# RMSNorm plus SiLU rewrite: uneven row blocks packed into four large SBUF slots, loads moved to the sync queue and stores to the scalar queue, per-block compute in one routine

A Trainium2 kernel in Tile, reviewed for correctness before it was run.

## The reference

~~~python
import numpy as np
def setup_inputs():
    batch, seq_len, hidden = 8, 1024, 2048
    return {
        "x": np.random.randn(batch, seq_len, hidden).astype(np.float32),
        "gamma": np.random.randn(hidden).astype(np.float32),
        "eps": np.float32(1e-5),
    }
def reference(x: np.ndarray, gamma: np.ndarray, eps: np.float32) -> np.ndarray:
    rms = np.sqrt(np.mean(x ** 2, axis=-1, keepdims=True) + eps)
    out = gamma * x / rms
    return (out * (1 / (1 + np.exp(-out)))).astype(np.float32)
import numpy as _np_drawn
_drawn = setup_inputs
def setup_inputs():
    _np_drawn.random.seed(199216027)
    return _drawn()
~~~

## The kernel before

This version passed the check below.

~~~python
from contextlib import ExitStack
import concourse.bass as bass
import concourse.tile as tile
from concourse import bass_utils, mybir
from concourse._compat import with_exitstack
ACT = mybir.ActivationFunctionType
ALU = mybir.AluOpType
@with_exitstack
def kernel_body(
    ctx: ExitStack,
    tc: tile.TileContext,
    x: bass.AP,
    gamma: bass.AP,
    eps: bass.AP,
    out: bass.AP,
):
    nc = tc.nc
    P = nc.NUM_PARTITIONS
    f32 = mybir.dt.float32
    x2 = x.flatten_outer_dims()
    o2 = out.flatten_outer_dims()
    n, d = x2.shape
    J = 4
    BUFS = 6
    nblk = n // (P * J)
    xb = x2.rearrange("(b p j) d -> b p (j d)", p=P, j=J)
    ob = o2.rearrange("(b p j) d -> b p (j d)", p=P, j=J)
    singles = ctx.enter_context(tc.tile_pool(name="singles", bufs=1))
    pool = ctx.enter_context(tc.tile_pool(name="pool", bufs=BUFS))
    small = ctx.enter_context(tc.tile_pool(name="small", bufs=2))
    psum = ctx.enter_context(tc.tile_pool(name="psum", bufs=1, space=bass.MemoryType.PSUM))
    Q = 4
    w = d // Q
    g = singles.tile([P, d], f32)
    eps_t = singles.tile([P, 1], f32)
    ones = singles.tile([P, P], f32)
    junk_a = psum.tile([P, d], f32, name="junk_a")
    junk_v = psum.tile([P, d], f32, name="junk_v")
    blocks, sss, rmss, rstds = {}, {}, {}, {}
    def load(b):
        xt = pool.tile([P, J * d], f32, name="xt")
        nc.scalar.dma_start(out=xt, in_=xb[b])
        blocks[b] = xt
    def row(b, j):
        return blocks[b][:, j * d:(j + 1) * d]
    def squares_scalar(b, loads=()):
        sss[b] = small.tile([P, J], f32, name="ss")
        for j in range(share(b)):
            nc.scalar.activation(out=junk_a, in_=row(b, j), func=ACT.Square,
                                 accum_out=sss[b][:, j:j + 1])
            if j == 0:
                for s in loads:
                    load(s)
    def squares_vector(b):
        for j in range(share(b), J):
            nc.vector.tensor_tensor_reduce(
                out=junk_v, in0=row(b, j), in1=row(b, j), scale=1.0, scalar=0.0,
                op0=ALU.mult, op1=ALU.add, accum_out=sss[b][:, j:j + 1])
    def share(b):
        return 1 if 4 <= b <= 12 and b % 2 == 0 else 2
    def root(b):
        rms = small.tile([P, J], f32, name="rms")
        nc.scalar.activation(out=rms, in_=sss.pop(b), func=ACT.Sqrt, scale=1.0 / d, bias=eps_t)
        rmss[b] = rms
    def invert(b):
        rstd = small.tile([P, J], f32, name="rstd")
        nc.vector.reciprocal(out=rstd, in_=rmss.pop(b))
        rstds[b] = rstd
    def multiply(b):
        for j in range(J):
            nc.vector.scalar_tensor_tensor(out=row(b, j), in0=row(b, j), scalar=rstds[b][:, j:j + 1],
                                           in1=g, op0=ALU.mult, op1=ALU.mult)
    def silu(b):
        for h in range(0, J, 2):
            cols = slice(h * d, (h + 2) * d)
            nc.scalar.activation(out=blocks[b][:, cols], in_=blocks[b][:, cols], func=ACT.Silu)
        store(b)
    def store(b):
        nc.sync.dma_start(out=ob[b], in_=blocks[b])
    with tc.manual_schedule():
        load(0)
        nc.vector.memset(ones, 1.0)
        nc.vector.memset(eps_t, float(eps))
        nc.scalar.activation(out=junk_a[:, 0:1], in_=ones[:, 0:1], func=ACT.Square)
        nc.sync.dma_start(out=g[0:1, :], in_=bass.AP(tensor=gamma.tensor, offset=gamma.offset, ap=[[d, 1], [1, d]]))
        for c in range(Q):
            cols = slice(c * w, (c + 1) * w)
            nc.tensor.matmul(junk_v[:, cols], ones[0:1, :], g[0:1, cols], start=True, stop=True)
        load(1)
        nc.vector.tensor_copy(out=g, in_=junk_v)
        nc.scalar.copy(out=junk_a[:, 0:1], in_=junk_v[:, d - 1:d])
        for b in range(2, BUFS):
            load(b)
        last = nblk - 1
        SOON = 3
        squares_scalar(0)
        squares_vector(0)
        root(0)
        invert(0)
        for b in range(last):
            loads = [b + 3] if BUFS <= b + 3 < nblk else []
            if b < SOON:
                multiply(b)
                squares_scalar(b + 1, loads)
                silu(b)
                squares_vector(b + 1)
                root(b + 1)
            elif b < last - 1:
                squares_scalar(b + 1, loads)
                squares_vector(b + 1)
                root(b + 1)
                multiply(b)
                silu(b)
            else:
                multiply(b)
                squares_scalar(b + 1)
                silu(b)
                squares_vector(b + 1)
                root(b + 1)
            if b + 1 < last:
                invert(b + 1)
        for j in range(J):
            if j == J // 2:
                invert(last)
            nc.vector.tensor_mul(out=row(last, j), in0=row(last, j), in1=g)
        for j in range(J):
            nc.scalar.activation(out=row(last, j), in_=row(last, j), func=ACT.Silu,
                                 scale=rstds[last][:, j:j + 1])
        store(last)
_INS = ['x', 'gamma', 'eps']
_OUTS = [((8, 1024, 2048), 'float32')]
_NUMBERS = {'eps': 9.999999747378752e-06}
def kernel(**inputs):
    import numpy as _np
    import concourse.bacc as _bacc
    import concourse.tile as _tile
    from concourse import mybir as _mybir
    from concourse.bass_utils import run_bass_kernel_spmd as _run
    nc = _bacc.Bacc("TRN2", target_bir_lowering=False, num_devices=1)
    arrays, args = {}, []
    for name in _INS:
        if name in _NUMBERS:
            args.append(_NUMBERS[name])
            continue
        a = _np.ascontiguousarray(inputs[name])
        if a.dtype.kind in "iu":
            a = a.astype(_np.int64)
        arrays[f"in_{name}_dram"] = a
        args.append(nc.dram_tensor(f"in_{name}_dram", a.shape, _mybir.dt.from_np(a.dtype), kind="ExternalInput").ap())
    for i, (shape, dtype) in enumerate(_OUTS):
        dt = _mybir.dt.from_np(_np.dtype(dtype))
        args.append(nc.dram_tensor(f"out_{i}_dram", shape, dt, kind="ExternalOutput").ap())
    with _tile.TileContext(nc) as tc:
        kernel_body(tc, *args)
    r = _run(nc, [arrays], core_ids=[0])
    got = tuple(r.results[0][f"out_{i}_dram"] for i in range(len(_OUTS)))
    return got[0]
~~~

## The change

The kernel replaces sixteen uniform four-row blocks in six slots with a table of fillings: a small two-row block and a four-row block first, then nine six-row blocks, then a four-row block, over four slots of six rows. Small blocks at the two ends shorten ramp-up and tail, while large DMAs carry the middle. Loads go out on the sync queue and stores on the scalar queue right after the SiLU that produces them. The first blocks and the last one multiply by gamma first and fold the reciprocal RMS into the SiLU scale, so that the vector engine need not wait for the square root before row 0's multiply.

~~~diff
--- before.py
+++ after.py
@@ -4,8 +4,23 @@
 from concourse import bass_utils, mybir
 from concourse._compat import with_exitstack
 ACT = mybir.ActivationFunctionType
 ALU = mybir.AluOpType
+FILLINGS = [
+    [(2, 2), (4, 4)],
+    [(6, 6)],
+    [(6, 6)],
+    [(6, 6)],
+    [(6, 6)],
+    [(6, 6)],
+    [(6, 6)],
+    [(6, 6)],
+    [(6, 6)],
+    [(6, 6)],
+    [(4, 4)],
+]
+SLOTS = 4
+SCALED = (0, 1, 2, 11)
 @with_exitstack
 def kernel_body(
     ctx: ExitStack,
     tc: tile.TileContext,
@@ -19,115 +34,99 @@
     f32 = mybir.dt.float32
     x2 = x.flatten_outer_dims()
     o2 = out.flatten_outer_dims()
     n, d = x2.shape
-    J = 4
-    BUFS = 6
-    nblk = n // (P * J)
-    xb = x2.rearrange("(b p j) d -> b p (j d)", p=P, j=J)
-    ob = o2.rearrange("(b p j) d -> b p (j d)", p=P, j=J)
+    ROWS = max(sum(j for j, _ in f) for f in FILLINGS)
+    assert sum(j for f in FILLINGS for j, _ in f) * P == n
     singles = ctx.enter_context(tc.tile_pool(name="singles", bufs=1))
-    pool = ctx.enter_context(tc.tile_pool(name="pool", bufs=BUFS))
-    small = ctx.enter_context(tc.tile_pool(name="small", bufs=2))
+    pool = ctx.enter_context(tc.tile_pool(name="pool", bufs=SLOTS))
+    small = ctx.enter_context(tc.tile_pool(name="small", bufs=3))
     psum = ctx.enter_context(tc.tile_pool(name="psum", bufs=1, space=bass.MemoryType.PSUM))
     Q = 4
     w = d // Q
     g = singles.tile([P, d], f32)
     eps_t = singles.tile([P, 1], f32)
     ones = singles.tile([P, P], f32)
     junk_a = psum.tile([P, d], f32, name="junk_a")
     junk_v = psum.tile([P, d], f32, name="junk_v")
-    blocks, sss, rmss, rstds = {}, {}, {}, {}
-    def load(b):
-        xt = pool.tile([P, J * d], f32, name="xt")
-        nc.scalar.dma_start(out=xt, in_=xb[b])
-        blocks[b] = xt
-    def row(b, j):
-        return blocks[b][:, j * d:(j + 1) * d]
-    def squares_scalar(b, loads=()):
-        sss[b] = small.tile([P, J], f32, name="ss")
-        for j in range(share(b)):
-            nc.scalar.activation(out=junk_a, in_=row(b, j), func=ACT.Square,
-                                 accum_out=sss[b][:, j:j + 1])
-            if j == 0:
-                for s in loads:
-                    load(s)
-    def squares_vector(b):
-        for j in range(share(b), J):
+    class Block:
+        pass
+    fillings, at, number = [], 0, 0
+    for f in FILLINGS:
+        blocks, r = [], 0
+        for j, per_store in f:
+            b = Block()
+            b.rows, b.per_store, b.offset, b.number = j, per_store, r, number
+            number += 1
+            b.x = x2[at:at + j * P, :].rearrange("(p j) d -> p (j d)", p=P, j=j)
+            b.out = o2[at:at + j * P, :].rearrange("(p j) d -> p (j d)", p=P, j=j)
+            blocks.append(b)
+            r += j
+            at += j * P
+        fillings.append(blocks)
+    def load(b, slot):
+        b.slot = slot
+        nc.sync.dma_start(out=rows(b, 0, b.rows), in_=b.x)
+    def fill(k):
+        slot = pool.tile([P, ROWS * d], f32, name="xt")
+        for b in fillings[k]:
+            load(b, slot)
+    def rows(b, j, k=1):
+        return b.slot[:, (b.offset + j) * d:(b.offset + j + k) * d]
+    def compute(b):
+        J = b.rows
+        half = J // 2
+        ss = small.tile([P, ROWS], f32, name="ss")
+        rms = small.tile([P, ROWS], f32, name="rms")
+        rstd = small.tile([P, ROWS], f32, name="rstd")
+        for j in range(half):
             nc.vector.tensor_tensor_reduce(
-                out=junk_v, in0=row(b, j), in1=row(b, j), scale=1.0, scalar=0.0,
-                op0=ALU.mult, op1=ALU.add, accum_out=sss[b][:, j:j + 1])
-    def share(b):
-        return 1 if 4 <= b <= 12 and b % 2 == 0 else 2
-    def root(b):
-        rms = small.tile([P, J], f32, name="rms")
-        nc.scalar.activation(out=rms, in_=sss.pop(b), func=ACT.Sqrt, scale=1.0 / d, bias=eps_t)
-        rmss[b] = rms
-    def invert(b):
-        rstd = small.tile([P, J], f32, name="rstd")
-        nc.vector.reciprocal(out=rstd, in_=rmss.pop(b))
-        rstds[b] = rstd
-    def multiply(b):
+                out=junk_v, in0=rows(b, j), in1=rows(b, j), scale=1.0, scalar=0.0,
+                op0=ALU.mult, op1=ALU.add, accum_out=ss[:, j:j + 1])
+        for j in range(half, J):
+            nc.scalar.activation(out=junk_a, in_=rows(b, j), func=ACT.Square,
+                                 accum_out=ss[:, j:j + 1])
+        nc.scalar.activation(out=rms[:, 0:J], in_=ss[:, 0:J], func=ACT.Sqrt, scale=1.0 / d, bias=eps_t)
+        scaled = b.number in SCALED
         for j in range(J):
-            nc.vector.scalar_tensor_tensor(out=row(b, j), in0=row(b, j), scalar=rstds[b][:, j:j + 1],
-                                           in1=g, op0=ALU.mult, op1=ALU.mult)
-    def silu(b):
-        for h in range(0, J, 2):
-            cols = slice(h * d, (h + 2) * d)
-            nc.scalar.activation(out=blocks[b][:, cols], in_=blocks[b][:, cols], func=ACT.Silu)
-        store(b)
-    def store(b):
-        nc.sync.dma_start(out=ob[b], in_=blocks[b])
+            if j == (1 if scaled else 0):
+                nc.vector.reciprocal(out=rstd[:, 0:J], in_=rms[:, 0:J])
+            if scaled:
+                nc.vector.tensor_mul(out=rows(b, j), in0=rows(b, j), in1=g)
+            else:
+                nc.vector.scalar_tensor_tensor(out=rows(b, j), in0=rows(b, j), scalar=rstd[:, j:j + 1],
+                                               in1=g, op0=ALU.mult, op1=ALU.mult)
+        step = 1 if scaled else 2
+        for j in range(0, J, step):
+            if scaled:
+                nc.scalar.activation(out=rows(b, j), in_=rows(b, j), func=ACT.Silu,
+                                     scale=rstd[:, j:j + 1])
+            else:
+                nc.scalar.activation(out=rows(b, j, 2), in_=rows(b, j, 2), func=ACT.Silu)
+            k = b.per_store
+            if (j + step) % k == 0:
+                first = j + step - k
+                nc.scalar.dma_start(out=b.out[:, first * d:(first + k) * d], in_=rows(b, first, k))
     with tc.manual_schedule():
-        load(0)
+        slot = pool.tile([P, ROWS * d], f32, name="xt")
+        load(fillings[0][0], slot)
         nc.vector.memset(ones, 1.0)
         nc.vector.memset(eps_t, float(eps))
+        nc.scalar.dma_start(out=g[0:1, :], in_=bass.AP(tensor=gamma.tensor, offset=gamma.offset, ap=[[d, 1], [1, d]]))
         nc.scalar.activation(out=junk_a[:, 0:1], in_=ones[:, 0:1], func=ACT.Square)
-        nc.sync.dma_start(out=g[0:1, :], in_=bass.AP(tensor=gamma.tensor, offset=gamma.offset, ap=[[d, 1], [1, d]]))
         for c in range(Q):
             cols = slice(c * w, (c + 1) * w)
             nc.tensor.matmul(junk_v[:, cols], ones[0:1, :], g[0:1, cols], start=True, stop=True)
-        load(1)
+        for b in fillings[0][1:]:
+            load(b, slot)
         nc.vector.tensor_copy(out=g, in_=junk_v)
-        nc.scalar.copy(out=junk_a[:, 0:1], in_=junk_v[:, d - 1:d])
-        for b in range(2, BUFS):
-            load(b)
-        last = nblk - 1
-        SOON = 3
-        squares_scalar(0)
-        squares_vector(0)
-        root(0)
-        invert(0)
-        for b in range(last):
-            loads = [b + 3] if BUFS <= b + 3 < nblk else []
-            if b < SOON:
-                multiply(b)
-                squares_scalar(b + 1, loads)
-                silu(b)
-                squares_vector(b + 1)
-                root(b + 1)
-            elif b < last - 1:
-                squares_scalar(b + 1, loads)
-                squares_vector(b + 1)
-                root(b + 1)
-                multiply(b)
-                silu(b)
-            else:
-                multiply(b)
-                squares_scalar(b + 1)
-                silu(b)
-                squares_vector(b + 1)
-                root(b + 1)
-            if b + 1 < last:
-                invert(b + 1)
-        for j in range(J):
-            if j == J // 2:
-                invert(last)
-            nc.vector.tensor_mul(out=row(last, j), in0=row(last, j), in1=g)
-        for j in range(J):
-            nc.scalar.activation(out=row(last, j), in_=row(last, j), func=ACT.Silu,
-                                 scale=rstds[last][:, j:j + 1])
-        store(last)
+        for k in range(1, SLOTS):
+            fill(k)
+        for k in range(len(fillings)):
+            for b in fillings[k]:
+                compute(b)
+            if k + SLOTS < len(fillings):
+                fill(k + SLOTS)
 _INS = ['x', 'gamma', 'eps']
 _OUTS = [((8, 1024, 2048), 'float32')]
 _NUMBERS = {'eps': 9.999999747378752e-06}
 def kernel(**inputs):
~~~

## The check

The check is the build for the chip, then a run in the instruction-level simulator with its race detector on. The run must end, and the outputs must be finite and agree with the reference within bounds. The ways it can end:

A. it passes
B. a data race: two accesses to the same memory (SBUF, PSUM or DRAM) that nothing orders, a PSUM bank conflict among them
C. a semaphore race: a wait that different increments can meet, or an increment or clear that is not ordered with a wait and can change what the wait sees
D. deadlock or hang: instructions wait on each other for ever, whether the build finds the cycle, the simulator stops, or the run times out
E. NaN or inf turns up in an output or on the way
F. wrong values: finite, but they differ from the reference by more than the check allows
G. a read of memory that was never written or still holds another tile's data, or an access out of bounds
H. the build refuses the kernel: no space, an operand or instruction that the hardware rules do not allow, or a check of the builder such as low-precision accumulation
I. the chip stops the program with an error

## The review, before the run

**Row coverage.** `FILLINGS` holds 2+4, nine times 6, and 4, which is 64 rows per partition. 64 × 128 = 8192 = 8 × 1024, so the assert holds. `at` advances by `j * P`, so the DRAM ranges are disjoint. Each `"(p j) d -> p (j d)"` view is contiguous per partition and is used identically for `b.x` and `b.out`. There are twelve blocks, numbered 0 to 11, and `SCALED` names 0, 1, 2 and 11.

**SBUF space.** A slot is 6 × 2048 × 4 = 49152 B, and four slots take 196608 B, the same as the old 6 × 32 KiB. `g` adds 8192, `ones` 512, `eps_t` 32 padded, and nine small slots 288. The total is about 205632 B, against roughly 208 KiB (212992 B) usable. Both `xt` allocations use the same variable name and the same `name`, so they share one tag.

**PSUM.** `junk_a` and `junk_v` take four banks each, eight in all, unchanged. After the start-up, `junk_a` belongs to ScalarE and `junk_v` to VectorE. PE writes `junk_v` before `tensor_copy(out=g, in_=junk_v)` reads it, and the first `tensor_tensor_reduce` follows on the same engine. The removed `nc.scalar.copy(out=junk_a[:, 0:1], in_=junk_v[:, d - 1:d])` fed nothing; it only delayed ScalarE's later loads.

**Slot reuse.** This is the place that deserves the least trust. `fill(k + SLOTS)` is traced after every `compute(b)` of filling k, so all accessors of the old tile precede the new first write. Filling 0 has two blocks in one tile, and the load of filling 4 must wait for both stores; both are traced earlier. The `b.slot` references outlive their use, but the old `blocks` dictionary did the same. Fills are 0, 1–3, then 4–10 for k = 0..6: eleven in total, each made once.

**Deadlock.** Sync carries only loads. A load waits on a store that sits on the scalar queue, and that store waits on SiLU, which waits on VectorE. No store waits on a later load. Within a block the chain is vector squares, scalar squares, `Sqrt`, reciprocal, multiplies, SiLU, store. In the scaled path only row 0's `tensor_mul` precedes the reciprocal, and VectorE itself squared that row. Every edge points forward in the manual order.

**Stores from the producing engine.** `nc.scalar.dma_start` reads what ScalarE has just written. Queue order alone would not make that safe, but Tile treats the sequencer and the engine as separate processors and emits the completion wait.

**Store arithmetic.** Block 0 has step 1 and k = 2, so it stores at j = 1 with `first` = 0. Blocks 1 and 11 store at j = 3. Block 2 has step 1 and k = 6, so it stores at j = 5. Unscaled blocks have step 2 and store at j = 4, after SiLU on pairs 0, 2 and 4. Each block is stored exactly once, after its last SiLU.

**Uninitialised columns.** `ss`, `rms` and `rstd` are six wide, but only `0:J` is read. Vector writes columns `0:half` and scalar `half:J`, so all are covered for J = 2, 4 and 6. The reciprocal runs at j = 1 or j = 0, before any reader of `rstd`. The last slot is filled to four rows and only those four are read.

**Small pool.** There are three tags with three slots each. The tiles are local to one block, and their last readers precede the next blocks' needs in trace order.

**Gamma broadcast.** The K = 1 matmul on `ones[0:1, :]` is unchanged. Moving the gamma load to the scalar queue leaves its dependency on the matmul intact. `tensor_copy` overwrites `g` only after the matmuls that read it.

**Operands and numerics.** Data are fp32 throughout. A 48 KiB run per partition is below 64 KiB. Scaled blocks compute silu(rstd·(x·g)), equal to the reference up to rounding and already used for the old last block. `scale=1.0 / d` with bias `eps_t` gives the mean plus eps.

Chances: A 93%, B 1.5%, C 0.5%, D 1.5%, E 0.5%, F 1%, G 0.5%, H 1.3%, I 0.2%.

Forecast: A.

## The result

The version passed the check. It also gave the right result on a Trainium2 chip.

## Why

The version passed the check and was right on a Trainium2 chip. No variant of this version with a part left out was run, so each slip below is reasoning from the code and was not run.

**Slot reuse.** There are eleven fillings and `SLOTS = 4`. Fillings 0 to 3 are loaded before the main loop. Trip k then traces every `compute(b)` of filling k and only afterwards `fill(k + SLOTS)`.

The new tile's first write therefore comes after every reader and writer of the tile it replaces, and Tile orders that load behind the earlier stores. For filling 4 that means the stores of both blocks of filling 0, since the two share one tile.

If `fill(k + SLOTS)` stood before the `compute` loop, the load would come first in code order. It would wait for a slot whose holder is the filling computed further down.

**Queues.** After start-up, sync carries only loads, and the stores go out through `nc.scalar.dma_start(out=b.out[...], in_=rows(b, first, k))`. A load may wait for an earlier store, but no store waits for a later load, so no cycle closes between the two queues.

The store reads what ScalarE has just computed. Standing behind the `Silu` in program order would not be enough; Tile's tracking of the tile supplies the completion wait.

**Partly used small tiles.** `ss`, `rms` and `rstd` are six columns wide, while blocks have 2, 4 or 6 rows. VectorE fills columns `0:half` of `ss`, ScalarE fills `half:J` of it, and `Sqrt` and the reciprocal are cut to `[:, 0:J]`. Using the full tiles in those two lines would have read columns never written for the two-row block and the four-row blocks.

**Position of the reciprocal.** It runs at j = 0, or at j = 1 in scaled blocks. The first scaled row uses only `tensor_mul` with `g`, so it needs no `rstd`. All `Silu` calls that take `scale=rstd[:, j:j + 1]` come after that loop. A one-row scaled block would never reach j = 1 and would read an unwritten `rstd`; the table has none.

**Store coverage.** The test `(j + step) % k == 0` meets the table cleanly.
- Block 0 stores at j = 1.
- Blocks 1 and 11 store at j = 3.
- Block 2, scaled, stores its six rows at j = 5.
- Unscaled blocks go by pairs and store at j = 4.

With `per_store` 3 in an unscaled six-row block, the test would hold only at j = 4. Rows 0 to 2 would then never be stored.

**Space.** Four slots of 49152 B plus the singles and small tiles come to about 205632 B, out of roughly 212992 B usable. Both `pool.tile` calls use the variable `slot` and the name `"xt"`, so they share four slots. A seven-row filling would need 229376 B for the slots alone.

**PSUM.** `junk_a` and `junk_v` take four banks each. PE writes `junk_v` once, one bank per matmul, and VectorE copies it into `g` before using it as scratch. In PSUM ScalarE writes only `junk_a`, so the two engines' squares never meet in a bank.

**Numbers.** In scaled blocks `(x·g)·rstd` replaces `(x·rstd)·g`, which differs only in rounding. The passing version before the change already did this for its last block.

**Not settled.** The result shows neither which waits Tile emitted nor how close the outputs came to the bound. No timing is shown, so whether the rewrite is faster is open.

## On a chip

A simulator pass leaves open how the chip's own `Sqrt` and `Silu` come out: the Trainium skill's page "ScalarE: Activation LUTs" describes them as piecewise cubics with a loose error budget for sqrt, and nothing shown says how the simulator evaluates them. Here the chip result was right, which closes that for the run made. Behaviour under other inputs or timings rests on nothing shown.

## The review in hindsight

The forecast of A was right. The deciding step was the slot-reuse paragraph: "`fill(k + SLOTS)` is traced after every `compute(b)` of filling k, so all accessors of the old tile precede the new first write." Together with the deadlock paragraph's observation that loads and stores sit on different queues and no store waits for a later load, it answers, given Tile's tracking of the tiles, the deadlock and stale-data cases for the large slots from the code. The per-block store count and the check that only `0:J` of the small tiles is read answered the missing-output case and the unwritten-read case for those tiles.

One real flaw is the remark that the removed `nc.scalar.copy(...)` "only delayed ScalarE's later loads". That its destination `junk_a` was never used as data follows from the code. Its purpose and its effect on timing are not shown by any run, and the argument did not need them.

## What to carry to other kernels

When uniform blocks become a table of uneven ones, check each distinct row count and mode separately: which columns of a shared-width tile are written and read, and whether the store condition covers every row exactly once. When several blocks share one slot, confirm that the refill stands in code order after the last use by all of them. Recount SBUF with the largest entry of the table, since that entry sets the size of every slot.
